# A change to a kernel

A Trainium2 kernel in raw Bass. Each change is traced through the code before it is run; then its result is given, and at the end why.

## The inputs

From the reference program:

~~~python
D_MODEL = 1024
BATCH = 1
SEQ = 256
DEPTH = 1
MEM_LEN = 256
MEM_HEADS = 4
MEM_HEAD_DIM = D_MODEL // MEM_HEADS
A_HEADS = 8
A_HEAD_DIM = 64
A_WIDTH = A_HEADS * A_HEAD_DIM
MOBA_BLOCK = 256
MOBA_TOPK = 3
B_HEADS = 4
B_QK_DIM = 64
B_V_DIM = 2 * B_QK_DIM
B_QK_WIDTH = B_HEADS * 2 * B_QK_DIM
B_WIDTH = B_HEADS * B_V_DIM
MIX_WIDTH = A_WIDTH + B_WIDTH
IN_WIDTH = 3 * A_WIDTH + 2 * B_QK_WIDTH + B_WIDTH
IN_SPLITS = [A_WIDTH, 2 * A_WIDTH, 3 * A_WIDTH, 3 * A_WIDTH + B_QK_WIDTH, 3 * A_WIDTH + 2 * B_QK_WIDTH]
N_ATT_HEADS = A_HEADS + B_HEADS
REL_BUCKETS = 32
REL_MAX_DIST = 128
D_FF = -(-8 * D_MODEL // (3 * 256)) * 256
Q_BLOCK = 128
EPS = 1e-6
NEG_INF = -1e30
DEPTH_2 = 2
N_A = DEPTH_2 // 2
N_B = DEPTH_2 - N_A
N_MEM = 256
HEAD_DIM = 64
RWKV_HEADS = 12
RWKV_DIM = RWKV_HEADS * HEAD_DIM
MEM_DIM = MEM_HEADS * HEAD_DIM
MIX_WIDTH_2 = RWKV_DIM + MEM_DIM
DECAY_LORA = 64
AAA_LORA = 64
MV_LORA = 32
GATE_LORA = 128
A_IN = RWKV_IN + MEM_DIM
MLA_HEADS = 12
def setup_inputs(seed=0):
    out = dict(first_inputs(seed))
    for name, value in second_inputs(seed + 1).items():
        if name != "x":
            out[name + "_2"] = value
    return out
def setup_inputs(seed=0):
    import zlib
    import numpy as np
    out = dict(_drawn_inputs(seed))
    spreads = {}
    factors = {'moba_out_g': 3.377,
     'diff_subln_g': 3.821,
     'cross_norm_g': 8.0,
     'mem_norm_g': 8.0,
     'ffn_norm_g': 3.448,
     'mem_norm_g_2': 8.0,
     'a_norm1_g_2': 2.951,
     'a_aaa_bias_2': 3.092,
     'a_lnx_g_2': 6.161,
     'a_lnx_b_2': 4.619,
     'a_norm2_g_2': 3.496,
     'kv_norm_g_2': 8.0,
     'kv_latent_g_2': 8.0,
     'b_norm1_g_2': 8.0,
     'b_q_norm_g_2': 8.0,
     'b_norm2_g_2': 4.796,
     'final_norm_g_2': 2.857}
    for name, (base, spread) in spreads.items():
        noise = np.random.default_rng([zlib.crc32(name.encode()), seed]).standard_normal(out[name].shape)
        drawn = base * np.exp(spread * noise) if base else spread * noise
        out[name] = __import__('jax').numpy.asarray(drawn.astype(out[name].dtype))
    for name, factor in factors.items():
        out[name] = (out[name] * factor).astype(out[name].dtype)
    return out
~~~

## The kernel

This version passes the check below. Parts that the changes do not touch are left out, as marked.

~~~python
import math
import numpy as np
import concourse.bass as bass
from concourse import mybir
F32 = mybir.dt.float32
F32R = mybir.dt.float32r
I32 = mybir.dt.int32
ACT = mybir.ActivationFunctionType
ALU = mybir.AluOpType
AX = mybir.AxisListType
P = 128
S = 256
# ... lines 13 to 27 left out
C = 64
NC = S // C
LEVELS = 5
# ... lines 31 to 35 left out
class Signal:
    def __init__(self, nc, name, step=1, **stages):
        self.sem, self.step = nc.alloc_semaphore(name), step
        self.first, self.count, at = {}, stages, 0
        for stage, n in stages.items():
            self.first[stage] = at
            at += n
    def at(self, stage, n):
        assert 0 <= n < self.count[stage], (stage, n)
        return self.sem, self.step * (self.first[stage] + n + 1)
    def all(self, stage):
        return self.at(stage, self.count[stage] - 1)
# ... lines 48 to 50 left out
    def at(self, chain, n):
        return self.chains[chain].at("all", n)
    def all(self, chain):
        return self.chains[chain].all("all")
    def of(self, chain):
        return self.chains[chain].sem
# ... lines 57 to 65 left out
JOBS = {}
# ... lines 67 to 101 left out
    units, of = [], {}
    for name, job in JOBS.items():
        of[name] = []
# ... lines 105 to 134 left out
ATTENTIONS = {"a": (8, 1, True), "b": (4, 2, True), "c": (4, 1, False), "m0": (4, 1, False), "m1": (4, 1, False),
# ... lines 136 to 143 left out
class Kernel:
    def __init__(self, nc, t, out_dram, total_units):
        self.nc, self.t, self.out_dram = nc, t, out_dram
        self.units, self.of = schedule()
# ... lines 148 to 202 left out
        rows = [n for n, j in JOBS.items() if len(j) == 5 and n not in RESIDUAL and n not in BY_CHANNELS and n[:3] != "ain"]
# ... lines 204 to 234 left out
    def rw_signals(self):
# ... lines 236 to 239 left out
        self.pe_once = Signal(nc, "pe_products", mixcols=1, cols=1, up=12, squares=1, gate=3, norms=3, rk=3)
        self.pool_once = Signal(nc, "pool_made", ident=1, half=1, ones=2, blocks=1, less=2, sig0=1, reset=1, causal=1, k_rot=2)
        self.act_once = Signal(nc, "act_made", table=2, lam=1, tanh=2, sig=6, lr=6, squares=1, factor=1, sqrt=1, gate=3, e1=1, e2=1, rk=3,
                               gated=1, v=8, sin=1, abs=1, cos=1, kcat=2)
        self.kept, self.shifted = Signal(nc, "tokens_kept", sh=SHB), Signal(nc, "tokens_shifted", sh=SHB)
        self.dve_once = Signal(nc, "dve_made", neg=1, mixcols=1, table=1, lam=3, masks=6, cols=3, scans=6, nrm=2,
                               kkn=6, kn=1, lrk=1, sf=1, r=2, rk=1, rest=2, angle=1, half=1,
                               k_turned=2, q_turned=6)
        both = 2 * LEVELS
        self.g_p = Signal(nc, "chunk_products", heads=RW_HEADS)
        self.g_v = Signal(nc, "chunk_products_masked", heads=RW_HEADS)
        self.xt0 = Signal(nc, "inverse_t_first", batch=4)
        self.w_p = ChainSignal(nc, "steps_made", both)
        self.w_v = ChainSignal(nc, "steps_masked", both)
# ... lines 254 to 256 left out
        self.kb_p = Signal(nc, "key_rows_turned", chunk=2 * (NC - 1))
        self.kb_a = Signal(nc, "key_rows_kept", chunk=2 * (NC - 1))
        self.rhs_p = ChainSignal(nc, "rhs_made", NC)
        self.rhs_a = ChainSignal(nc, "rhs_kept", NC)
        self.av_p = Signal(nc, "rhs_of_values_made", chunk=2 * (NC - 1))
        self.u_p = ChainSignal(nc, "u_made", NC)
        self.u_a = ChainSignal(nc, "u_kept", NC)
        self.st_p = Signal(nc, "states_made", chunk=NC - 1)
        self.st_v = Signal(nc, "states_kept", chunk=NC - 1)
        self.y_p = Signal(nc, "y_made", chunk=NC)
        self.sq_a = Signal(nc, "y_squares", chunk=NC)
        self.var_p = Signal(nc, "y_variances", chunk=NC)
        self.ln_a = Signal(nc, "y_logs", chunk=NC)
        self.rs_a = Signal(nc, "y_inverse_deviations", chunk=NC)
        self.t_v = Signal(nc, "y_gated", chunk=NC)
        self.o_v = Signal(nc, "y_out", chunk=NC + 1)
        self.o_hi = Signal(nc, "y_out_hi", chunk=NC + 1)
        self.o_lo = Signal(nc, "y_out_lo", chunk=NC + 1)
# ... lines 275 to 283 left out
    def memory(self):
# ... lines 285 to 291 left out
        at = nc.sbuf_base + (-nc.sbuf_base) % 64
# ... lines 293 to 314 left out
        self.state_factor = self.sb("state_factor", [P, RWB, NC - 1])
# ... lines 316 to 324 left out
        self.bank = [nc.alloc_psum_tensor(f"bank{b}", [P, 512], F32)[:, :] for b in range(8)]
# ... lines 326 to 361 left out
        self.cs, self.sig = work("cumulated", 8, [P, RWB, NC, C + 1]), work("decay_sigmoid", 14.125, [P, RWB, NC, C + 1])
        self.down, self.up = work("decay_down", 14.125, [P, RWB, NC, C + 1]), work("decay_up_exp", 8, [P, RWB, NC, C + 1])
        self.sqk, self.nrm = work("removal_key_squares", 24, [P, RWB, S]), work("inverse_norms", 21.5, [RW_HEADS, S])
        self.reset = work("chunk_starts", 20.25, [P, NC, C + 1])
        self.fac, self.rk = work("key_factor", 30, [P, RWB, S]), in_channels("r_k", 6.125, [P, RWB, S])
        self.ar, self.bk = work("a_and_r", 24, [P, RWB, NC, 2 * C]), work("b_and_k", 36, [P, RWB, NC, 2 * C])
        self.gate = self.xn[:, :, 0:RW].rearrange("p t (j s) -> p j t s", s=S)
        self.gated, self.rest = in_channels("gate_and_gain", 6.125, [P, RWB, S]), in_channels("y_rest", 0, [P, RWB, S])
        self.vu = work("v_and_u", 84.5, [P, NC, RW])
        self.g_places = [(h, n, work(f"chunk_products_{h}", kb, [P, n, NC, 2 * C])) for h, n, kb in ((0, 6, 68), (6, 3, 14), (9, 3, 48))]
# ... lines 372 to 376 left out
        self.rhs, self.state = work("rhs", 44, [P, 2, RWB, C]), work("state", 80, [P, NC, RWB, C])
# ... lines 378 to 413 left out
        return self.gcols[:, c0:c0 + KT] if b is None else self.gcols[:, c0 + b:c0 + b + 1]
    def split_gain(self, stage, part, b):
        if stage == "n1":
            return self.gn1[:, b:b + 1]
        return self.gain_cols(("kv", "b1")[part] if stage == "kvb" else stage, b)
    def split_target(self, stage, part):
        return (self.KH, self.KL) if (stage, part) == ("kvb", 0) else (self.XH, self.XL)
    def rstd_cols(self, stage):
        if stage in ROW_NORMS:
            return self.row_rstd[:, ROW_NORMS.index(stage), :]
        return self.ch_rstd[:, CH_NORMS.index(stage), 0:2]
    def product_bank(self, name, n):
        return self.bank[((4, 5, 6, 7) if len(JOBS[name]) == 2 else JOBS[name][4])[n]]
    def product_block(self, name, m):
        return self.product_bank(name, m // 2)[:, (m % 2) * S:(m % 2 + 1) * S]
    def job_norm(self, name):
        return {"in": "mix", "kv_m": "mem2", "kvd": "kvb", "bin": "kvb"}.get(
            name[:4] if name[:4] == "kv_m" else name[:-1] if name[:3] != "kvd" else name)
    def attention(self, tag):
        n, step, bias = ATTENTIONS[tag]
        spans = (P, S) if bias else (S, S)
        dv = {"b": P, "c": 256}.get(tag, 64)
        return n, step, spans, (0, spans[0]), sum(spans), dv
    def logit_operands(self, tag, h, tok, k):
        span = self.attention(tag)[2][tok]
        t0 = tok * P
        if tag == "c":
            return self.cqT[:, 2 * h + k, t0:t0 + P], self.cross_kT[:, 2 * h + k, 0:span]
        if tag == "l":
            return self.q96[:, h, t0:t0 + P], self.k96[:, h, 0:span]
        q, kt = {"m0": (self.qmT, self.mem_kT[0]), "m1": (self.qmT1, self.mem_kT[1]), "a": (self.qT[0], self.kT[0]),
                 "b": (self.qT[1], self.kT[1])}[tag]
        p0 = 64 * (h % 2)
        return q[p0:p0 + 64, h // 2, t0:t0 + P], kt[p0:p0 + 64, h // 2, 0:span]
    def values_of(self, tag, i, j):
        if tag == "a":
            return self.proj[:, j, 64 * i:64 * i + 64]
        if tag == "b":
            return self.proj[:, j, 512 + 128 * i:640 + 128 * i]
        if tag == "c":
            return self.cross_v[:, j, 256 * i:256 * i + 256]
        if tag == "l":
            return self.kv[:, j, P * i + 64:P * i + 128]
        return self.mem_v[int(tag[1])][:, j, 64 * i:64 * i + 64]
    def head_out(self, tag, i):
        at, w = {"a": (0, 64), "b": (512, P), "c": (0, 256), "l": (0, 64)}.get(tag, (RW, 64))
        return self.xn[:, :, at + w * i:at + w * (i + 1)]
    def head_bias(self, tag, h):
        return self.causal[:, :] if tag == "l" else self.bias[:, h if tag == "a" else A_HEADS + h // 2, :]
    def exps(self, tag, j):
        n, step, _, _, total, _ = self.attention(tag)
        size, slot = 384 if total == 384 else 512, j % (4 if step == 2 else 2)
        return self.ebuf[:, slot * size:slot * size + total]
    def values_bank(self, tag, j):
        return 3 if tag in ("m0", "m1") else 2 + j % 2
    def gain_of(self, name):
        return self.gains[GAINS[name][0] % 2][:, 0:GAINS[name][2]]
    def gain_loaded(self, name):
        return self.io_gain[GAINS[name][0] % 2], 16 * (GAINS[name][0] // 2 + 1)
    def heads_bank(self, stage, n):
        if stage == "l":
            return LATENT_TURNS[n][2]
        return {"mk0": 4, "mk1": 5, "m1": 6}.get(stage, 4 + n % 4)
    def latent_heads(self, n):
        which, pair, _ = LATENT_TURNS[n]
        return (self.k96 if which == "k" else self.q96)[:, 2 * pair:2 * pair + 2, :]
    def scale_of(self, tag):
        return {"c": 0.0625, "l": float(QK) ** -0.5}.get(tag, 0.125)
    def col(self, name, b):
        return self.cols[:, COL_OF[name] + b:COL_OF[name] + b + 1]
Y_BANK, VARIANCE_BANK = (7, 7, 7, 6), (7, 7, 2, 3)
ROW_NORMS = ("mix", "mem", "moba", "mem2", "lat", "qlat")
CH_NORMS = ("cross", "ffn0", "n1", "ffn1", "kvb", "ffn2", "last")
COL_OF, ROWS_LOADED = {}, 0
for _n, _w in (("a_shift_mu_2", SHB * P), ("a_decay_bias_2", RW), ("a_aaa_bias_2", RW), ("a_k_k_2", RW), ("a_k_a_2", RW),
               ("a_r_k_2", RW), ("a_lnx_g_2", RW), ("a_lnx_b_2", RW)):
    COL_OF[_n] = ROWS_LOADED
# ... lines 491 to 504 stand in the diff
    for level in range(1, LEVELS + 1):
        order += [("first", 2, level), ("first", 3, level)] + [(piece, n, 0) for piece, n in beside.pop(0)]
        order += [("second", 2, level), ("second", 3, level)] + [(piece, n, 0) for piece, n in beside.pop(0)]
    order += [(piece, n, 0) for piece, n in (
        ("u", 2), ("memory", 0), ("low", 9), ("state", 2), ("scale", 0), ("low", 10), ("values", 3), ("rhs", 3), ("low", 11), ("before", 2),
        ("scale", 1), ("u", 3), ("low", 12), ("low", 13), ("y", 2), ("before", 3), ("low", 14), ("low", 15), ("y", 3), ("variance", 2), ("way", 0), ("variance", 3), ("way", 1), ("scale", 2), ("scale", 3))]
    return order
def key_side(c):
    return slice(C * (c % 2), C * (c % 2) + C)
def removal_side(c):
    return key_side(c + 1)
def out_parts(c):
    return [(c, 0, RWB)] if c < NC - 1 else [(c, 4, RWB), (c + 1, 0, 4)]
def tensor_program(k):
    nc, PE, bank, ident = k.nc, k.nc.tensor, k.bank, k.ident[:, :]
    def matmul(out, lhs, rhs, start, stop):
        return nc.tensor.matmul(out, lhs, rhs, start=start, stop=stop)
    def warm(n, b):
        for _ in range(n):
            nc.tensor.transpose(bank[b][:, 0:P], ident, ident)
    def turns(stage, groups, *after):
        for sem, value in after:
            PE.wait_ge(sem, value)
        for n in groups:
            tok, k0, m = TURNS[stage][n]
            b = bank[k.turn_bank(stage, n)]
            for j in range(m):
                t = nc.tensor.transpose(b[:, j * P:(j + 1) * P], k.turn_source(stage, tok, k0 + j), ident)
            t.then_inc(k.turned.sem, 1)
    known = set()
    def turned_ready(stage, tok, kk, low):
        n = next(n for n, g in enumerate(TURNS[stage]) if g[0] == tok and g[1] <= kk < g[1] + g[2])
        if (stage, n, low) not in known:
            known.add((stage, n, low))
            PE.wait_ge(*(k.ch_lo if low else k.ch_hi).at(stage, n))
    def split_ready(stage, part, kk, low):
        if (stage, part, kk, low) not in known:
            known.add((stage, part, kk, low))
            PE.wait_ge(*(k.x_lo if low else k.x_hi).at(stage, KT * part + kk))
    PASSES = ((0, k.w_hi), (0, k.w_lo), (1, k.w_hi))
    def product(name, i, x, turned=None, split=None):
        u, k0, n = k.of[name][i]
        _, _, _, _, _, width, pitch = k.units[u]
        banks, first, final = JOBS[name][4], i == 0, i == len(k.of[name]) - 1
        s, segs = u % RING, [(c, min(512, width - c)) for c in range(0, width, 512)]
        PE.wait_ge(k.lo_done, u + 1)
        for tok in range(NT):
            for p_, (low, w) in enumerate(PASSES):
                for kk in range(n):
                    if turned is not None:
                        turned_ready(turned, tok, k0 + kk, low)
                    if split is not None:
                        split_ready(split[0], split[1], k0 + kk, low)
                    for c, cw in segs:
                        m = matmul(bank[banks[tok * len(segs) + c // 512]][:, 0:cw], x[low][:, k0 + kk, tok * P:(tok + 1) * P],
                                   w[:, s, kk * pitch + c:kk * pitch + c + cw], first and p_ == 0 and kk == 0,
                                   final and p_ == 2 and kk == n - 1)
            if final and tok == 0:
                m.then_inc(k.tok0.sem, 1)
        m.then_inc(k.used, 1)
    def first_product(x):
        PE.wait_ge(k.hi_done, 1)
        for p_, (low, w) in enumerate(((0, k.w_hi), (1, k.w_hi), (0, k.w_lo))):
            if p_ == 2:
                PE.wait_ge(k.lo_done, 1)
            for m_ in range(4):
                for kk in range(4):
                    for tok in range(NT):
                        turned_ready("mix", tok, kk, low)
                    m = matmul(k.product_block("in0", m_), w[:, 0, kk * 512 + m_ * P:kk * 512 + (m_ + 1) * P], x[low][:, kk, :],
                               p_ == kk == 0 and m_ % 2 == 0, False)
        m.then_inc(k.used, 1)
    def job(name, x, turned=None, split=None):
        for i in range(len(k.of[name])):
            product(name, i, x, turned, split)
    def channel_block(out, u, cols, k0, n, pitch, x, start, stop, turned=None, split=None):
        s = u % RING
# ... lines 582 to 591 left out
    def channel_product(name, i, x, turned=None, split=None, between=None):
        u, k0, n = k.of[name][i]
        _, _, _, _, _, width, pitch = k.units[u]
        first, final, tiles = i == 0, i == len(k.of[name]) - 1, width // P
        PE.wait_ge(k.lo_done, u + 1)
        for m_ in range(tiles):
            m = channel_block(k.product_block(name, m_), u, m_ * P, k0, n, pitch, x, first and m_ % 2 == 0,
# ... lines 599 to 649 left out
    def attention(tag, between=None, after=0):
        n, step, spans, off, total, dv = k.attention(tag)
        bias = ATTENTIONS[tag][2]
        for i in range(n + 2 + after):
            if i < n:
                for h in range(i * step, (i + 1) * step):
# ... lines 656 to 663 left out
            if 1 <= i <= n:
                e = k.exps(tag, (i - 1) * step)
                b = bank[6 + (i - 1) % 2]
                PE.wait_ge(*(k.inverse.at(tag, i - 1) if step == 2 else k.exped.at(tag, i - 1)))
# ... lines 668 to 705 left out
    nc.tensor.transpose(bank[3][:, 0:KT], k.gain_rows[0:KT, :], k.ident[0:KT, 0:KT]).then_inc(k.pe_once.sem, 1)
# ... lines 707 to 736 left out
    def beside_a(i):
        if i == 4:
# ... lines 739 to 743 left out
            nc.tensor.transpose(bank[3][:, P:P + n], k.gain_rows[0:n, :], k.ident[0:n, 0:n]).then_inc(k.pe_once.sem, 1)
# ... lines 745 to 878 left out
    for g in range(2):
        name = f"aout{g}"
        way_part(name, 0, range(4), (0, 1), False, ready=None if g else NC - 1).then_inc(k.used, 1)
        way_part(name, 1, range(4), (0, 1, 2, 3), False, True, None if g else NC).then_inc(k.used, 1)
# ... lines 883 to 903 left out
        rows = k.kcat if which == "k" else k.qr
# ... lines 905 to 949 left out
            if b % 4 == 3:
                m.then_inc(k.last_turned.sem, 1)
    def squares_of(b, first, final):
        for tok in range(NT):
            m = matmul(bank[4][:, tok:tok + 1], k.sq["last"][:, b, tok * P:(tok + 1) * P], k.mean_col[:, 0:1], first and tok == 0,
                       final and tok == 1)
        return m
    PE.wait_ge(*k.sums.all("last"))
    squares_of(0, True, False)
    squares_of(1, False, False)
    PE.wait_ge(*k.ch_squares.at("last", 2))
    squares_of(4, False, False)
    squares_of(5, False, False)
    PE.wait_ge(*k.ch_squares.at("last", 3))
    squares_of(6, False, False)
    squares_of(7, False, True).then_inc(k.ms.sem, 1)
    turned_back(range(KT))
def recurrence_tensor(k, matmul, heads_turned, attention, way_part, projection):
    nc, PE, bank, ident = k.nc, k.nc.tensor, k.bank, k.ident[:, :]
    sh, ar, bk = k.sh, k.ar, k.bk
    def decays(m_):
        for b in range(2 * m_, 2 * m_ + 2) if m_ < 3 else ():
            if b == 0:
                PE.wait_ge(k.io_lora, 64)
                PE.wait_ge(*k.r_kept.all("n1"))
                PE.wait_ge(*k.act_once.at("tanh", 0))
            if b >= 2:
                PE.wait_ge(*k.act_once.at("sig", b - 2))
            matmul(bank[4 + b % 2][:, 0:S], k.decay_up[0:64, b * P:(b + 1) * P], sh[0:64, 18, :], True,
                   True).then_inc(k.pe_once.sem, 1)
    def rates(m_):
        for b in range(2 * m_, 2 * m_ + 2) if m_ < 3 else ():
            if b == 0:
                PE.wait_ge(*k.shifted.at("sh", SHIFTED.index(18)))
            if b >= 2:
                PE.wait_ge(*k.act_once.at("lr", b - 2))
            matmul(bank[6 + b % 2][:, 0:S], k.aaa_up[64:P, b * P:(b + 1) * P], sh[64:P, 18, :], True,
                   True).then_inc(k.pe_once.sem, 1)
    def squares_and_gates(m_):
        if m_ == 0:
            PE.wait_ge(*k.act_once.at("squares", 0))
            PE.wait_ge(*k.act_once.all("lr"))
            PE.wait_ge(k.io_const, 64)
            for b in range(RWB):
                m = matmul(bank[7][0:RW_HEADS, 0:S], k.head_of[:, b, :], k.sqk[:, b, :], b == 0, b == RWB - 1)
            m.then_inc(k.pe_once.sem, 1)
        else:
            if m_ == 1:
                PE.wait_ge(*k.act_once.all("sig"))
                PE.wait_ge(*k.act_once.at("tanh", 1))
            for j in range(2):
                b = 2 * (m_ - 1) + j
                m = matmul(bank[3 + m_][:, j * S:(j + 1) * S], k.gate_up[:, b * P:(b + 1) * P], sh[:, 19, :], j == 0, j == 1)
            m.then_inc(k.pe_once.sem, 1)
    projection(2, 0)
    projection(2, 1, decays)
    projection(3, 0, rates)
    projection(3, 1, squares_and_gates)
    def norms(m_):
        if m_:
            return
        PE.wait_ge(*k.dve_once.at("nrm", 1))
        for n in range(3):
            PE.wait_ge(*k.act_once.at("gate", n))
            for j in range(2):
                m = matmul(bank[4 + n][:, j * S:(j + 1) * S], k.head_of_t[:, (2 * n + j) * P:(2 * n + j + 1) * P], k.nrm[:, :], True,
                           True)
            m.then_inc(k.pe_once.sem, 1)
    projection(4, 0, norms)
    PE.wait_ge(*k.dve_once.all("kkn"))
    def beside_m0(i):
        if i < 2:
            projection(5, i)
        if i == 1:
            PE.wait_ge(*k.raw_made.at("ain", 7))
    attention("m0", beside_m0)
    PE.wait_ge(*k.exped.all("m0"))
    PE.wait_ge(*k.pt.all("m0"))
# ... lines 1028 to 1034 stand in the diff
                matmul(bank[n][:, :].rearrange("p (k t) -> p k t", k=2), k.same_head[:, :], k.rk[:, 2 * n:2 * n + 2, :], True,
                       True).then_inc(k.pe_once.sem, 1)
        if h >= 4:
            PE.wait_ge(*k.g_v.at("heads", h - 3))
        for c in range(NC):
            for q in range(2):
                r0 = 64 * q
                m = matmul(bank[4 + (h + q) % 4][:, c * P:(c + 1) * P], bk[r0:r0 + 64, h // 2, c, :], ar[r0:r0 + 64, h // 2, c, :], c == 0,
                           c == NC - 1)
                if c == NC - 1:
                    m.then_inc(k.g_p.sem, 1)
    PE.wait_ge(*k.act_once.all("rk"))
    PE.wait_ge(*k.o.all("m0"))
    for piece, n, level in recurrence_order():
        if piece == "first":
            q, m, h0 = n % 2, n // 2, 6 * (n % 2)
            at = LEVELS * m + level - 1
            PE.wait_ge(*k.x_v.at(f"q{q}", at))
            for j in range(6):
                for e in range(2):
                    c, side = 2 * m + e, removal_side(e)
                    mm = matmul(bank[2 * q][side, j * C:(j + 1) * C], k.g[h0 + j][side, c, 0:C], k.xi[q][side, j, :], j == 0, j == 5)
            mm.then_inc(k.w_p.of(f"q{q}"), 1)
        elif piece == "second":
            q, m, h0 = n % 2, n // 2, 6 * (n % 2)
            at = LEVELS * m + level - 1
            PE.wait_ge(*k.w_v.at(f"q{q}", at))
            for j in range(6):
                for e in range(2):
                    side = removal_side(e)
                    mm = matmul(bank[2 * q + 1][side, j * C:(j + 1) * C], k.w[q][side, j, :], k.xt[side, m, h0 + j, :], j == 0, j == 5)
            mm.then_inc(k.xt_p.of(f"q{q}"), 1)
        elif piece == "rows":
            if n == 0:
                PE.wait_ge(*k.shifted.all("sh"))
                PE.wait_ge(*k.pool_once.at("blocks", 0))
            if n < 2:
                PE.wait_ge(*k.g_v.all("heads"))
            else:
                PE.wait_ge(*k.act_once.at("v", 2 * n - 3))
            tok, blocks = n // 2, ((0, 1, 2, 3), (4, 5))[n % 2]
            for i, b in enumerate(blocks):
                mm = matmul(bank[6 + n % 2][:, i * P:(i + 1) * P], sh[:, 2 * RWB + b, tok * P:(tok + 1) * P], k.centring[:, :],
                            i == 0, i == len(blocks) - 1)
            mm.then_inc(k.ht_turned.sem, 1)
        elif piece == "keys":
            PE.wait_ge(*(k.kb_a.at("chunk", 2 * n - 1) if n else k.g_v.all("heads")))
            for j, blocks in enumerate(((0, 1, 2, 3), (4, 5))):
                for i, b in enumerate(blocks):
                    mm = nc.tensor.transpose(bank[4 + j][:, i * P:(i + 1) * P], bk[:, b, n, :], ident)
                mm.then_inc(k.kb_p.sem, 1)
        elif piece in ("values", "rhs"):
            rows, out_rows, last = key_side(n), removal_side(n), n % 2
            if piece == "values" or n == 0:
                if n == 0:
                    PE.wait_ge(*k.kb_a.all("chunk"))
                    PE.wait_ge(*k.act_once.all("v"))
                else:
                    for q in range(2):
                        PE.wait_ge(*k.u_a.at(f"q{q}", n - 1))
                for q in (1 - last, last):
                    for b in range(RWB):
                        h = 2 * b + q
                        mm = matmul(bank[4 + q][out_rows, b * C:(b + 1) * C], k.g[h][rows, n, 0:C], k.vu[rows, n, h * C:(h + 1) * C],
                                    b == 0, n == 0 and b == RWB - 1)
                    mm.then_inc(k.av_p.sem if n else k.rhs_p.of(f"q{q}"), 1)
            else:
                PE.wait_ge(*k.av_p.at("chunk", 2 * n - 1))
                PE.wait_ge(*k.st_v.at("chunk", n - 1))
                for q in (1 - last, last):
                    for b in range(RWB):
                        r0 = 64 * q
                        mm = matmul(bank[4 + q][out_rows, b * C:(b + 1) * C], ar[r0:r0 + 64, b, n, 0:C], k.state[r0:r0 + 64, n, b, :],
                                    False, b == RWB - 1)
                    mm.then_inc(k.rhs_p.of(f"q{q}"), 1)
        elif piece == "u":
            rows = removal_side(n)
            for q in range(2):
                PE.wait_ge(*k.rhs_a.at(f"q{q}", n))
            for x in range(2):
                PE.wait_ge(*k.xt_v.at(f"q{x}", LEVELS * (n // 2) + LEVELS - 1))
# ... lines 1116 to 1120 left out
        elif piece == "state":
# ... lines 1122 to 1132 left out
        elif piece == "before":
            if n == 0:
                PE.wait_ge(*k.kb_a.all("chunk"))
            elif n == 1:
                PE.wait_ge(*k.ln_a.at("chunk", 0))
            elif n == 2:
# ... lines 1139 to 1147 left out
        elif piece == "y":
# ... lines 1149 to 1155 left out
        elif piece == "memory":
# ... lines 1157 to 1162 left out
        elif piece == "variance":
# ... lines 1164 to 1168 left out
        elif piece == "way":
# ... lines 1170 to 1177 left out
def vector_program(k):
    nc, V, bank = k.nc, k.nc.vector, k.bank
# ... lines 1180 to 1259 left out
        V.scalar_tensor_tensor(out=low[:, b, :], in0=k.x[:, b, :], scalar=k.split_gain(stage, part, b), in1=hi[:, b, :].bitcast(F32),
                               op0=ALU.mult, op1=ALU.subtract).then_inc(k.x_lo.sem, 1)
# ... lines 1262 to 1286 left out
        V.tensor_reduce(out=k.R[:, j, :], in_=k.sq[stage + "_2" * j][:, :, :].rearrange("p k t -> p t k"), axis=AX.X,
                        op=ALU.add).then_inc(k.sums.sem, 1)
# ... lines 1289 to 1292 left out
    def heads_copied(stage, n, dst, rows=P):
        V.wait_ge(*k.ht_turned.at(stage, n))
        V.tensor_copy(dst, bank[k.heads_bank(stage, n)][0:rows, :].rearrange("p (k t) -> p k t", k=2)).then_inc(k.ht_v.sem, 1)
    def attention(tag, between=None, finish=None):
        n, step, spans, off, total, dv = k.attention(tag)
# ... lines 1298 to 1300 left out
        def inverse(i):
            h = i * step
            for j in range(h, h + step):
                V.wait_ge(*k.exped.at(tag, j))
                r = V.reciprocal(stat(j)[:, 4:6], stat(j)[:, 2:4])
                if step == 2:
                    k.dve.mark(r)
            if step == 1:
# ... lines 1309 to 1324 left out
        for i in range(n + 2 + (finish is not None)):
            if i < n:
                for h in range(i * step, (i + 1) * step):
# ... lines 1328 to 1342 left out
                    if h >= 4 and step == 1:
# ... lines 1344 to 1357 left out
                if step == 2:
                    inverse(i)
            if 1 <= i <= n and step == 1:
                inverse(i - 1)
            if 2 <= i < n + 2 and step == 1:
# ... lines 1363 to 1383 left out
    V.wait_ge(*k.pe_once.at("mixcols", 0))
# ... lines 1385 to 1410 left out
    V.tensor_reduce(out=k.lamb[:, 0:2], in_=k.lprod[:, :, :], axis=AX.X, op=ALU.add).then_inc(k.dve_once.sem, 1)
# ... lines 1412 to 1417 left out
    def beside_a(i):
        if i == 4:
# ... lines 1420 to 1423 left out
            V.wait_ge(*k.pe_once.at("cols", 0))
# ... lines 1425 to 1517 left out
        V.scalar_tensor_tensor(out=k.x[:, b, :], in0=k.x[:, b, :], scalar=k.gain_cols("final", b), in1=k.R[:, 0, :], op0=ALU.mult,
                               op1=ALU.mult).then_inc(k.x1.sem, 1)
# ... lines 1520 to 1533 left out
        k.dve.mark(V.scalar_tensor_tensor(out=red, in0=around, scalar=-part, in1=src, op0=ALU.mult, op1=ALU.add))
# ... lines 1535 to 1602 left out
    for half in range(2):
        V.wait_ge(*k.last_turned.at("last", half))
        V.tensor_scalar(k.xn[:, 0, 512 * half:512 * half + 512], bank[half][:, :], k.rstd_cols("last")[:, 0:1], None,
# ... lines 1606 to 1611 left out
def recurrence_vector(k, attention, product, low_part, split):
    nc, V, bank, sh = k.nc, k.nc.vector, k.bank, k.sh
# ... lines 1614 to 1623 left out
        at = SHIFTED.index(b)
# ... lines 1625 to 1627 left out
    def shift_pair(g, n):
        for b in AIN_PAIRS[g][n]:
            at = SHIFTED.index(b)
            V.wait_ge(*k.raw_made.at("ain", raw_of(g, n)))
            V.wait_ge(*k.kept.at("sh", at))
            V.scalar_tensor_tensor(out=sh[:, b, 1:S], in0=k.raw[at // 2 % 2][:, at % 2, 0:S - 1], scalar=k.col("a_shift_mu_2", b),
                                   in1=sh[:, b, 1:S], op0=ALU.mult, op1=ALU.add).then_inc(k.shifted.sem, 1)
# ... lines 1635 to 1639 left out
    shift_pair(0, 0)
    raw_pair(1, 1)
    shift_pair(1, 0)
    shift_pair(1, 1)
# ... lines 1644 to 1647 left out
    shift_pair(2, 0)
    shift_pair(2, 1)
# ... lines 1650 to 1653 left out
        V.tensor_tensor_scan(out=cs[:, b, :, :].rearrange("p c t -> p (c t)"), data0=k.reset[:, :, :].rearrange("p c t -> p (c t)"),
                             data1=k.sig[:, b, :, :].rearrange("p c t -> p (c t)"), initial=0.0, op0=ALU.mult,
                             op1=ALU.add).then_inc(k.dve_once.sem, 1)
    product("ain3", 1)
    V.wait_ge(*k.pe_once.at("squares", 0))
    V.tensor_scalar(k.nrm[:, :], bank[7][0:RW_HEADS, 0:S], 1e-24, None, ALU.max).then_inc(k.dve_once.sem, 1)
    raw_pair(3, 0)
    V.wait_ge(*k.act_once.at("sqrt", 0))
    V.reciprocal(k.nrm[:, :], k.nrm[:, :]).then_inc(k.dve_once.sem, 1)
    raw_pair(3, 1)
    shift_pair(3, 0)
    shift_pair(3, 1)
    for b in range(RWB):
        V.wait_ge(*k.pe_once.at("norms", b // 2))
        V.scalar_tensor_tensor(out=kk[:, b, :], in0=kB[:, b, :], scalar=k.col("a_k_k_2", b),
                               in1=bank[4 + b // 2][:, b % 2 * S:(b % 2 + 1) * S], op0=ALU.mult, op1=ALU.mult).then_inc(k.dve_once.sem, 1)
    V.wait_ge(*k.act_once.at("factor", 0))
    V.wait_ge(*k.dve_once.all("kkn"))
    V.tensor_tensor(kB, kB, k.fac[:, :, :], ALU.mult).then_inc(k.dve_once.sem, 1)
    product("ain4", 0)
    raw_pair(4, 0)
    V.tensor_tensor(lr[:, :, :], kk[:, :, :], lr[:, :, :], ALU.mult).then_inc(k.dve_once.sem, 1)
    shift_pair(4, 0)
    product("ain5", 0)
    product("ain5", 1)
    def of_chunks(a, half):
        return a[:, 3 * half:3 * half + 3, :].rearrange("p b (m e t) -> p (b m) e t", e=2, t=C)
    def decays(a, half, t0):
        return a[:, 3 * half:3 * half + 3, :, t0:t0 + C].rearrange("p b (m e) t -> p (b m) e t", e=2)
    def removals(half):
        return ar[:, 3 * half:3 * half + 3, :, 0:C].rearrange("p b (m e) t -> p (b m) e t", e=2)
    def queries(half):
        return ar[:, 3 * half:3 * half + 3, :, C:2 * C].rearrange("p b (m e) t -> p (b m) e t", e=2)
    pairs = k.bk[:, :, :, :].rearrange("p b (m e) z -> p (b m) (e z)", e=2)
    def additions(half):
        return pairs[:, 6 * half:6 * half + 6, C:3 * C].rearrange("p n (e t) -> p n e t", e=2)
    def keys(half, e):
        return pairs[:, 6 * half:6 * half + 6, 3 * C * e:3 * C * e + C]
    def products(half):
        V.wait_ge(*k.act_once.at("e2", 0))
        V.wait_ge(*k.dve_once.at("kn", 0))
        V.wait_ge(*k.dve_once.at("lrk", 0))
        k.dve.mark(V.scalar_tensor_tensor(out=removals(half), in0=of_chunks(kk, half), scalar=-1.0, in1=decays(k.down, half, 0),
                                          op0=ALU.mult, op1=ALU.mult))
        k.dve.mark(V.tensor_tensor(additions(half), of_chunks(lr, half), decays(k.up, half, 1), ALU.mult))
        for e in range(2):
            k.dve.mark(V.tensor_tensor(keys(half, e), of_chunks(kB, half)[:, :, e, :], decays(k.up, half, 1)[:, :, e, :], ALU.mult))
    def beside_m0(i):
        if i == 0:
            products(0)
        if i == 1:
            products(1)
            V.tensor_tensor(k.state_factor[:, :, :], k.down[:, :, 0:NC - 1, C:C + 1].rearrange("p b c o -> p b (c o)"),
                            k.up[:, :, 1:NC, 0:1].rearrange("p b c o -> p b (c o)"), ALU.mult).then_inc(k.dve_once.sem, 1)
        if i == 2:
            V.wait_ge(*k.shifted.at("sh", SHIFTED.index(5)))
            V.wait_ge(*k.dve.so_far())
            for half in range(2):
                V.tensor_tensor(queries(half), of_chunks(rB, half), decays(k.down, half, 1), ALU.mult).then_inc(k.dve_once.sem, 1)
        if i == 3:
            raw_pair(5, 0)
            raw_pair(5, 1)
        if i == 4:
            for b in range(RWB):
                r = V.scalar_tensor_tensor(out=k.rk[:, b, :], in0=rB[:, b, :], scalar=k.col("a_r_k_2", b), in1=kB[:, b, :], op0=ALU.mult,
                                           op1=ALU.mult)
                if b < RWB - 1:
                    k.dve.mark(r)
            r.then_inc(k.dve_once.sem, 1)
    attention("m0", beside_m0)
    split["end"] = k.total_units
    def side_columns(n):
        return k.masks[:, n:n + 1, :].to_broadcast((P, 6, C))
    def masked(h):
        V.wait_ge(*k.g_p.at("heads", h))
        V.tensor_tensor(k.g[h][:, :, :], bank[4 + h % 4][:, :].rearrange("p (c z) -> p c z", c=NC),
                        k.masks[:, 0:2, :].rearrange("p a t -> p (a t)").unsqueeze(1).to_broadcast((P, NC, 2 * C)),
                        ALU.mult).then_inc(k.g_v.sem, 1)
# ... lines 1732 to 1739 stand in the diff
                if h0 <= first < h0 + 6:
                    k.dve.mark(V.tensor_tensor(k.xt[side, m, first:first + n_, :], g[side, :, c, 0:C],
                                               k.masks[side, 2:3, :].to_broadcast((C, n_, C)), ALU.mult))
        V.wait_ge(*k.dve.so_far())
        V.tensor_tensor(k.xt[:, m, h0:h0 + 6, :], k.xt[:, m, h0:h0 + 6, :], k.unit[:, :].unsqueeze(1).to_broadcast((P, 6, C)),
                        ALU.add).then_inc(k.xt0.sem, 1)
    def turn(n):
# ... lines 1747 to 1770 stand in the diff
            xt = k.xt[:, m, h0:h0 + 6, :]
            V.tensor_tensor(xt, bank[2 * q + 1][:, 0:6 * C].rearrange("p (h t) -> p h t", h=6), xt, ALU.add).then_inc(k.xt_v.of(f"q{q}"), 1)
            if level < LEVELS:
                V.wait_ge(*k.xt_v.at(f"q{q}", at))
                turn(n)
            elif n < 2:
                V.wait_ge(*k.xt0.at("batch", n + 2))
                turn(n + 2)
        elif piece == "rest" and n == 0:
            V.wait_ge(*k.act_once.all("rk"))
            V.tensor_tensor(rest[:, :, :], rest[:, :, :], sh[:, 2 * RWB:3 * RWB, :], ALU.mult).then_inc(k.dve_once.sem, 1)
        elif piece == "rest":
            V.wait_ge(*k.act_once.all("gate"))
            V.wait_ge(*k.dve_once.at("rest", 0))
            for b in range(RWB):
                r = V.scalar_tensor_tensor(out=rest[:, b, :], in0=rest[:, b, :], scalar=k.col("a_lnx_b_2", b),
                                           in1=k.gate[:, b // 2, b % 2, :], op0=ALU.add, op1=ALU.mult)
                if b < RWB - 1:
                    k.dve.mark(r)
            r.then_inc(k.dve_once.sem, 1)
        elif piece == "state":
            V.wait_ge(*k.st_p.at("chunk", n))
            V.tensor_tensor(k.state[:, n + 1, :, :], bank[6][:, 0:RWB * C].rearrange("p (b v) -> p b v", b=RWB),
                            k.state_factor[:, :, n:n + 1].to_broadcast((P, RWB, C)), ALU.mult).then_inc(k.st_v.sem, 1)
        elif piece == "low":
            low_part(k.of["aout0"][0][0] + n // 4, n % 4)
        elif piece in ("rhs", "u") and n >= 2:
            kept_by_dve(k, piece, n)
        elif piece == "memory":
            V.wait_ge(*k.m_hi.all("one"))
            low, hi = k.OC["amix"][1][:, RWB:KT, :], k.OC["amix"][0][:, RWB:KT, :]
            V.tensor_tensor(low, bank[7][:, :].rearrange("p (k t) -> p k t", k=2), hi.bitcast(F32), ALU.subtract).then_inc(k.m_lo.sem, 1)
        elif piece == "y":
            V.wait_ge(*k.sq_a.at("chunk", n))
            V.wait_ge(*k.act_once.at("gated", 0))
            V.tensor_tensor(k.ys[n].rearrange("p (b t) -> p b t", b=RWB), bank[Y_BANK[n]][:, 0:RWB * C].rearrange("p (b t) -> p b t", b=RWB),
                            k.gated[:, :, n * C:(n + 1) * C], ALU.mult).then_inc(k.t_v.sem, 1)
        elif piece == "scale":
            V.wait_ge(*k.rs_a.at("chunk", n))
            V.wait_ge(*k.t_v.at("chunk", n))
            V.wait_ge(*k.dve_once.all("rest"))
            tokens = slice(n * C, (n + 1) * C)
            for part, b0, b1 in out_parts(n):
                ys, rs = (x[:, b0 * C:b1 * C] for x in (k.ys[n], k.ysq[n % 2]))
                k.dve.mark(V.tensor_tensor(ys, ys, rs, ALU.mult))
                V.wait_ge(*k.dve.so_far())
                ys = ys.rearrange("p (b t) -> p b t", t=C)
                V.tensor_tensor(ys, ys, rest[:, b0:b1, tokens], ALU.add).then_inc(k.o_v.sem, 1)
            for m in ((), (2, 3))[n - 2] if n >= 2 else (n,):
                tokens = slice(m * C, (m + 1) * C)
                for part, b0, b1 in out_parts(m):
                    V.wait_ge(*k.o_hi.at("chunk", part))
                    V.tensor_tensor(k.OC["amix"][1][:, b0:b1, tokens], k.ys[m][:, b0 * C:b1 * C].rearrange("p (b t) -> p b t", t=C),
                                    k.OC["amix"][0][:, b0:b1, tokens].bitcast(F32), ALU.subtract).then_inc(k.o_lo.sem, 1)
def kept_by_dve(k, piece, n):
    V, made = k.nc.vector, k.bank[5][removal_side(n), 0:RWB * C].rearrange("p (b v) -> p b v", b=RWB)
    if piece == "rhs":
        V.wait_ge(*k.rhs_p.at("q1", n))
        V.tensor_copy(k.rhs[removal_side(n), 1, :, :], made).then_inc(k.rhs_a.of("q1"), 1)
    else:
        V.wait_ge(*k.u_p.at("q1", n))
        V.tensor_copy(solutions(k, n, 1), made).then_inc(k.u_a.of("q1"), 1)
def solutions(k, n, q):
    return k.vu[removal_side(n), n, :].rearrange("p (b q v) -> p b q v", q=2, v=C)[:, :, q, :]
def scalar_program(k):
    nc, A, bank = k.nc, k.nc.scalar, k.bank
    split = {"n": 0, "end": k.of["aout0"][0][0]}
    def hi(n):
        while split["n"] < min(n, split["end"]):
            u = split["n"]
            s = u % RING
            A.wait_ge(k.loaded[s], 16 * (u // RING + 1))
            if u >= RING:
                A.wait_ge(k.used, u - RING + 1)
            A.activation(k.w_hi[:, s, :], k.w_raw[:, s, :], ACT.Copy).then_inc(k.hi_done, 1)
            split["n"] += 1
    def squares(stage, rows, width, junk=None):
# ... lines 1848 to 1850 left out
    def channels_hi(stage, turns):
        high, _ = k.turn_target(stage)
        for n in turns:
            tok, k0, m = TURNS[stage][n]
            A.wait_ge(*k.turned.at(stage, n))
            A.activation(high[:, k0:k0 + m, tok * P:(tok + 1) * P],
                         bank[k.turn_bank(stage, n)][:, 0:m * P].rearrange("p (k t) -> p k t", k=m),
                         ACT.Copy).then_inc(k.ch_hi.sem, 1)
    def gained_hi(stage, gained, groups=(0, 1, 2, 3)):
        high, _ = k.turn_target(stage)
        for n in groups:
# ... lines 1862 to 1864 left out
            A.activation(high[cols], gained[cols], ACT.Copy).then_inc(k.ch_hi.sem, 1)
# ... lines 1866 to 1882 left out
    def kept_of(name):
        if name in k.kept_a.count:
            heads_kept(name)
        elif name not in BY_CHANNELS:
# ... lines 1887 to 1891 left out
    def split_hi(stage, part, b):
        high, _ = k.split_target(stage, part)
        A.activation(high[:, b, :], k.x[:, b, :], ACT.Copy, scale=k.split_gain(stage, part, b)).then_inc(k.x_hi.sem, 1)
# ... lines 1895 to 1909 left out
    def heads_copied(stage, n, dst, rows=P):
        A.wait_ge(*k.ht_turned.at(stage, n))
        A.activation(dst, bank[k.heads_bank(stage, n)][0:rows, :].rearrange("p (k t) -> p k t", k=2), ACT.Copy).then_inc(k.ht_a.sem, 1)
    def attention(tag, between=None, finish=None):
        n, step, spans, off, total, dv = k.attention(tag)
        bias = ATTENTIONS[tag][2]
        for i in range(n + 2 + (finish is not None)):
            if i < n:
                for h in range(i * step, (i + 1) * step):
# ... lines 1919 to 1921 left out
                    if step == 1 and h >= 2:
                        A.wait_ge(*k.e_turned.at(tag, h - 2))
                    if step == 2 and i >= 2:
# ... lines 1925 to 1939 left out
            if 2 <= i < n + 2 and step == 2:
# ... lines 1941 to 1981 left out
    for tile, (at, n) in enumerate(((P, P), (0, S))):
# ... lines 1983 to 2074 left out
    A.wait_ge(*k.dve_once.at("half", 0))
# ... lines 2076 to 2128 left out
    for half in range(2):
        A.wait_ge(*k.last_turned.at("last", half))
        A.activation(k.xn[:, 1, 512 * half:512 * half + 512], bank[2 + half][:, :], ACT.Copy,
                     scale=k.rstd_cols("last")[:, 1:2]).then_inc(k.last_rows_a.sem, 1)
def recurrence_scalar(k, attention, product, hi, split):
    A, bank, sh = k.nc.scalar, k.bank, k.sh
# ... lines 2135 to 2150 left out
    for b in range(RWB):
        A.wait_ge(*k.pe_once.at("up", b))
        A.activation(k.sig[:, b, :, 1:C + 1], bank[4 + b % 2][:, 0:S].rearrange("p (c t) -> p c t", c=NC), ACT.Sigmoid,
# ... lines 2154 to 2157 left out
    for b in range(RWB):
        A.wait_ge(*k.pe_once.at("up", RWB + b))
# ... lines 2160 to 2175 left out
    for n in range(3):
        A.wait_ge(*k.pe_once.at("gate", n))
# ... lines 2178 to 2193 left out
    for n in range(3):
        A.wait_ge(*k.pe_once.at("rk", n))
        A.activation(k.rest[:, 2 * n:2 * n + 2, :], bank[n][:, :].rearrange("p (t s) -> p t s", t=2), ACT.Copy).then_inc(k.act_once.sem, 1)
# ... lines 2197 to 2203 left out
    for piece, n, level in recurrence_order():
# ... lines 2205 to 2210 left out
        elif piece == "keys":
# ... lines 2212 to 2214 left out
        elif piece == "rhs":
# ... lines 2216 to 2220 left out
        elif piece == "u":
# ... lines 2222 to 2225 left out
        elif piece == "high":
            hi(k.of["aout0"][0][0] + n + 1)
        elif piece == "y":
# ... lines 2229 to 2232 left out
        elif piece == "memory":
            A.wait_ge(*k.m_p.all("one"))
            A.activation(k.OC["amix"][0][:, RWB:KT, :], bank[7][:, :].rearrange("p (k t) -> p k t", k=2), ACT.Copy).then_inc(k.m_hi.sem, 1)
        elif piece == "variance":
            A.wait_ge(*k.var_p.at("chunk", n))
            A.activation(k.ysq[n % 2], bank[VARIANCE_BANK[n]][:, 0:RWB * C], ACT.Ln, bias=k.lnx_eps[:, 0:1]).then_inc(k.ln_a.sem, 1)
        elif piece == "scale":
# ... lines 2240 to 2250 left out
def gpsimd_program(k):
# ... lines 2252 to 2308 left out
    G.wait_ge(*k.pool_once.at("half", 0))
# ... lines 2310 to 2393 left out
def sync_program(k):
# ... lines 2395 to 2400 left out
    for half in range(2):
        cols = slice(512 * half, 512 * half + 512)
        for tok, rows in enumerate((k.last_rows_v, k.last_rows_a)):
            SP.wait_ge(*rows.at("last", half))
# ... lines 2405 to 2431 left out
def triangle_masks():
    r, c = np.arange(P)[:, None], np.arange(P)[None, :]
    masks = [r < c, r <= c, r < c, r <= c, r > c]
    for level in range(7):
        size = 1 << level
# ... lines 2437 to 2439 left out
def constants():
    half = 16
    inv_freq = np.power(10000.0, -np.arange(half, dtype=np.float64) / half).astype(np.float32)
# ... lines 2443 to 2489 left out
~~~

## The check

Each version is built for the chip and then run in the instruction-level simulator with its race detector on. The run must end, and the outputs must be finite and agree with the reference within bounds. A version can fail by a data race, a semaphore race, a deadlock, NaN or inf, wrong values, a read of memory that it has not written, or a refusal by the build. The simulator fills memory that was never written with NaN and refuses most reads of bytes that still belong to an earlier tile.

## Change 1, to the kernel above

~~~diff
--- before.py
+++ after.py
@@ -491,14 +491,15 @@
     ROWS_LOADED += _w // P
 def recurrence_order():
     order = []
-    for level in range(1, LEVELS + 1):
-        order += [("first", 0, level), ("first", 1, level)]
-        order += [("rows", 2 * level - 4, 0)] if 2 <= level < 4 else []
+    order += [("first", 0, 1), ("second", 0, 1), ("high", 0, 0), ("first", 1, 1), ("first", 0, 2), ("shift", 0, 0), ("second", 1, 1)]
+    for level in range(2, LEVELS + 1):
+        order += ([("first", 0, level)] if level > 2 else []) + [("first", 1, level)]
+        order += [("rows", 2 * level - 4, 0)] if level < 4 else []
         order += [("high", level - 1, 0)] if level <= 4 else []
-        order += [("keys", level - 2, 0)] if 2 <= level < NC + 1 else [("batch", 2, 0)] if level == 1 else []
+        order += [("keys", level - 2, 0)] if level < NC + 1 else []
+        order += [("batch", 3, 0)] if level == LEVELS else []
         order += [("second", 0, level), ("second", 1, level)]
-        order += [("rows", 2 * level - 3, 0)] if 2 <= level < 4 else []
-        order += [("batch", 3, 0)] if level == 1 else [("rest", level - 2, 0)] if level < 4 else []
+        order += [("rows", 2 * level - 3, 0), ("rest", level - 2, 0)] if level < 4 else [("batch", 2, 0)] if level == 4 else []
     beside = [[("rhs", 0), ("low", 0)], [("u", 0), ("low", 1)], [("state", 0), ("low", 2)], [("values", 1), ("rhs", 1), ("low", 3)],
               [("u", 1), ("low", 4)], [("before", 0), ("y", 0), ("low", 5)], [("state", 1), ("variance", 0), ("low", 6)],
               [("before", 1), ("y", 1), ("low", 7)], [("values", 2), ("rhs", 2)], [("variance", 1), ("low", 8)]]
@@ -1028,7 +1029,7 @@
     for h in range(0, RW_HEADS, 2):
         if h in (0, 6):
             PE.wait_ge(*k.dve_once.at("r", h // 6))
-        if h == 6:
+        if h == 10:
             PE.wait_ge(*k.dve_once.at("rk", 0))
             PE.wait_ge(*k.raw_made.all("ain"))
             for n in range(3):
@@ -1732,8 +1733,6 @@
     def first_inverse(n):
         m, h0 = n // 2, 6 * (n % 2)
         V.wait_ge(*k.g_v.at("heads", h0 + 5))
-        if n == 0:
-            V.wait_ge(*k.pe_once.all("rk"))
         for e in range(2):
             side, c = removal_side(e), 2 * m + e
             for first, n_, g in k.g_places:
@@ -1747,24 +1746,30 @@
         q, m, h0 = n % 2, n // 2, 6 * (n % 2)
         V.transpose(k.xi[q][:, :, :].rearrange("p h t -> p (h t)"),
                     k.xt[:, m, h0:h0 + 6, :].rearrange("p h t -> p (h t)")).then_inc(k.x_v.of(f"q{q}"), 1)
+    def step(n, level):
+        q, at = n % 2, LEVELS * (n // 2) + level - 1
+        V.wait_ge(*k.w_p.at(f"q{q}", at))
+        V.tensor_tensor(k.w[q][:, :, :], bank[2 * q][:, 0:6 * C].rearrange("p (h t) -> p h t", h=6), side_columns(2 + level),
+                        ALU.mult).then_inc(k.w_v.of(f"q{q}"), 1)
     V.wait_ge(*k.dve_once.all("r"))
     for half in range(2):
         for h in range(6 * half, 6 * half + 6):
             masked(h)
+        if half:
+            step(0, 1)
         first_inverse(half)
         V.wait_ge(*k.xt0.at("batch", half))
         turn(half)
-    shift_pair(5, 0)
-    shift_pair(5, 1)
     rest = k.rest
     for piece, n, level in recurrence_order():
         if piece == "batch":
             first_inverse(n)
         elif piece == "first":
-            q, at = n % 2, LEVELS * (n // 2) + level - 1
-            V.wait_ge(*k.w_p.at(f"q{q}", at))
-            V.tensor_tensor(k.w[q][:, :, :], bank[2 * q][:, 0:6 * C].rearrange("p (h t) -> p h t", h=6), side_columns(2 + level),
-                            ALU.mult).then_inc(k.w_v.of(f"q{q}"), 1)
+            if (n, level) != (0, 1):
+                step(n, level)
+        elif piece == "shift":
+            shift_pair(5, 0)
+            shift_pair(5, 1)
         elif piece == "second":
             q, m, h0, at = n % 2, n // 2, 6 * (n % 2), LEVELS * (n // 2) + level - 1
             V.wait_ge(*k.xt_p.at(f"q{q}", at))
~~~

### Trace

1. The hunks, in order.
 - `recurrence_order`: level 1 is unrolled as first(0,1), second(0,1), high 0, first(1,1), first(0,2), a new "shift", second(1,1). Batch 2 moves to the end of level 4, and batch 3 to level 5 before the seconds.
 - Tensor queue: the three `k.rk` products into banks 0 to 2 move from h == 6 to h == 10.
 - `first_inverse(0)` loses `V.wait_ge(*k.pe_once.all("rk"))`.
 - Vector queue: the "first" body becomes `step`. `step(0, 1)` runs before `first_inverse(1)`. `shift_pair(5, ...)` moves into the piece "shift".

2. New level lists, run by hand.
 - Level 2: first(1,2), rows 0, high 1, keys 0, second(0,2), second(1,2), rows 1, rest 0.
 - Level 3: first(0,3), first(1,3), rows 2, high 2, keys 1, both seconds, rows 3, rest 1.
 - Level 4: both firsts, high 3, keys 2, both seconds, batch 2.
 - Level 5: both firsts, batch 3, both seconds.
 - Every (q, level) first and second appears once, and rows 0–3, keys 0–2, high 0–3, rest 0–1 and batches 2–3 appear once. The per-chain counts still match `ChainSignal`.

3. Does `step(0, 1)` before the loop deadlock? It waits for `w_p` q0 at 0.
 - The tensor queue issues first(0,1) after all heads, after `act_once.all("rk")` and after `o.all("m0")`.
 - The heads need `g_v` up to index 7 (h = 10), and masked(0..11) all precede `step(0, 1)`.
 - The products at h == 10 need `dve_once` rk (beside_m0, i == 4) and `raw_made.all("ain")` (i == 3). Both come earlier on the vector queue.
 - first(0,1) needs `x_v` q0 at 0, and `turn(0)` ran in the half == 0 trip.
 - The scalar copies of rk need only `pe_once` rk in their printed wait; the scalar lines before them are left out. The printed lines show no cycle.

4. Does the interleaved order hang?
 - Vector: second(0,1) waits `xt_p` q0 at 0. The tensor queue makes that once `w_v` q0 at 0 is posted by `step(0, 1)`. It then adds and runs `turn(0)`, so `x_v` q0 reaches 2.
 - Tensor: first(1,1) waits for `turn(1)`, already done. first(0,2) waits `x_v` q0 at 1, done by second(0,1). second(1,1) waits `w_v` q1 at 0.
 - Vector: step(1,1) and step(0,2) wait on those two firsts and nothing later, then come shift and second(1,1).
 - The loop body skips (0,1), so `w_v` q0 is not incremented twice. This closes.

5. Bank and buffer reuse in that interleave.
 - first(0,1) overwrites bank 0, which the scalar rk copies read; `act_once.all("rk")` orders it.
 - first(0,2) overwrites bank 0 after `x_v` q0 at 1. That increment follows `xt_p`, which follows the second product, which waited `w_v`, and `w_v` fires when `step(0, 1)` has read bank 0.
 - step(0,2) overwrites `k.w[0]`, whose reader second(0,1) finished before `xt_p` reached 1. q0 uses banks 0 and 1, q1 uses 2 and 3, so no pair shares a bank. This closes.

6. `shift_pair(5, ...)` comes later. Who needs it?
 - rows 0 on the tensor queue waits `shifted.all("sh")` and is issued after first(1,2). first(1,2) needs second(1,1), which follows shift on the vector queue: no cycle.
 - rest 0 reads the shifted blocks. Before it comes second(0,2), whose `xt_p` the tensor queue posts after rows 0 passed the `shifted` wait, so the read is ordered behind the write.
 - `k.raw` is now read after the first writes to `k.w[0]` and `k.w[1]`, and before it was read ahead of them. The place of `k.w` is in left-out lines. Nothing printed puts it on `raw`.

7. Batches 2 and 3.
 - `xt0` is incremented in the order 0, 1, 2, 3 as before.
 - At level 5 second(0,5) waits batch 2 and second(1,5) waits batch 3; both `first_inverse` calls precede them on the vector queue.
 - `turn(2)` makes the sixth `x_v` on q0, which is index 5, as first(2,1) expects.
 - Their input `k.g` is still read by first(2, ...), first(3, ...) and "values" at chunk 3, so it stays live.

8. The rk products at h == 10. Banks 0 to 2 see no other tensor write between h == 6 and h == 10, since heads use 4 + (h + q) % 4. The head products of h = 6 and 8 go to banks 4–7 after `g_v` 3 and 5, as before. The now later `raw_made.all` wait sat behind heads 0 to 5 already, on the same four banks, so it was not what protected banks 4–7. This closes.

9. The removed wait. Once it is gone, `first_inverse(0)` writes `k.xt` after `g_v` 5, and nothing orders that behind the rk products at h == 10, which read `k.rk`. Does `k.xt` share bytes with `k.rk`?
 - `k.rk` is `in_channels("r_k", 6.125, [P, RWB, S])` and `k.gated` has the same offset and shape, hence the same bytes.
 - `gated` follows rk in `act_once` and precedes the v copies, and is read by "y" up to chunk 3. `k.xt` is used by the inverse steps and "u" over that same period. The passing version could not have had `k.xt` or `k.xi` on those bytes, so the race on `k.rk` is excluded. `k.rest` at offset 0 is excluded likewise.

10. What else could the wait have covered? Tensor work before head 5's products is already implied by `g_p`, since the Trainium skill's TensorE page has matmuls complete in program order. There remain the vector engine's own reads of `rB` and `kB` in the rk step, and `first_inverse(0)` covers these by its own wait for `g_v` 5, which the later `masked(5)` posts. If `k.xt` lies on those, the pair is an earlier read and a later write on one in-order queue. Six `masked` operations stand between, the last of which waited for `g_p` 5. The address of `k.xt` is left out, but this wait covers those reads wherever it lies.

11. Forecast. Chains, counts and banks all close. The riskiest access is the `k.xt` write in `first_inverse(0)` without the rk wait; the shared offset of `r_k` and `gate_and_gain` closes it. Behind it stand the unseen places of `k.w` against `k.raw`. If it fails, a data race is the likeliest form.

Verdict before the run: it passes the check (chance of passing: 73 in 100).

### Result

The version passed the check. It also gave the right result on a Trainium2 chip.

## Why change 1 passed

A near version deadlocked:

~~~text
DeadlockException: Deadlock detected!
simulate(): machine quiescent with 64 timeline(s) still parked — deadlock:
  core 0 I-10971: parked on SemWait { wait: SyncWait { sync_type: semaphore, id: 185, ant_name: Some("inverse_t_first"), wait_mode: sem_ge_imm, wait_value: Some(4), wait_reg: None }, receive_overhead_ns: 7 }
  core 0 I-12728: parked on SemWait { wait: SyncWait { sync_type: semaphore, id: 198, ant_name: Some("rhs_made_0"), wait_mode: sem_ge_imm, wait_value: Some(1), wait_reg: None }, receive_overhead_ns: 8 }
[cut]
~~~

From that version to this one:

~~~diff
--- before.py
+++ after.py
@@ -498,6 +498,7 @@
         order += [("high", level - 1, 0)] if level <= 4 else []
         order += [("keys", level - 2, 0)] if level < NC + 1 else []
+        order += [("batch", 3, 0)] if level == LEVELS else []
         order += [("second", 0, level), ("second", 1, level)]
-        order += [("rows", 2 * level - 3, 0), ("rest", level - 2, 0)] if level < 4 else [("batch", level - 2, 0)]
+        order += [("rows", 2 * level - 3, 0), ("rest", level - 2, 0)] if level < 4 else [("batch", 2, 0)] if level == 4 else []
     beside = [[("rhs", 0), ("low", 0)], [("u", 0), ("low", 1)], [("state", 0), ("low", 2)], [("values", 1), ("rhs", 1), ("low", 3)],
               [("u", 1), ("low", 4)], [("before", 0), ("y", 0), ("low", 5)], [("state", 1), ("variance", 0), ("low", 6)],
~~~

The easiest place to break is where `recurrence_order` puts the last two batches. On the vector queue `piece == "batch"` runs `first_inverse(n)`, whose final add increments `xt0`. A "second" piece at `level == LEVELS` with `n < 2` executes `V.wait_ge(*k.xt0.at("batch", n + 2))`, so second(1, 5) waits for `xt0` to reach 4. Both are on one queue, so the batch must be issued first.

The near version appended `("batch", level - 2, 0)` after the seconds, so batch 3 came behind second(1, 5). The vector queue then waited for an increment that it would issue only later. The message shows this: a wait on `inverse_t_first` for 4. The wait on `rhs_made_0` for 1 is likely downstream: the tensor queue stands at first(3, 1), which needs `turn(3)`, and the first "rhs" piece comes after it.

Here `[("batch", 3, 0)] if level == LEVELS` stands before the level's seconds, and batch 2 closes level 4. The adds that bring `xt0` to 3 and to 4 are both issued before second(0, 5), and so before second(1, 5). The rule follows from the code and the message. The other moved waits close; the run with the race detector reported no race from the removed `pe_once` wait, and the chip's result was right.

The trace in hindsight. Step 7 decided it: batch 2 precedes second(0, 5) and batch 3 precedes second(1, 5); the near version had the first of these and lacked the second. Recounted: `turn(2)` is the sixth `x_v` on q0, index 5, as first(2, 1) asks; `g_v` index 7 at h = 10 is right. Step 6 rested on the left-out place of `k.w`. Step 9 took the use of `k.xt` in "u" partly from left-out lines. The simulator run found no race on those accesses, which settles the doubts for its check; the right result on the chip agrees.

To carry over. When pieces of a shared order list are moved, check for each engine that a piece which increments a semaphore is issued before the piece on the same queue that waits for that count, above all at the last level, where the wait names a different batch.
